# A change to a kernel

A Trainium2 kernel in raw Bass. Each change is traced through the code before it is run; then its result is given, and at the end why.

## The inputs

From the reference program:

~~~python
D_MODEL = 1024
BATCH = 1
SEQ = 128
DEPTH = 4
DEC_BATCH = 1
DEC_SEQ = 256
PAST_LEN = 128
GRID_W = 64
N_MIXERS = 3
N_HEADS = 16
N_KV_HEADS = 4
HEAD_DIM = 64
Q_PER_KV = N_HEADS // N_KV_HEADS
QKV_DIM = (N_HEADS + 2 * N_KV_HEADS) * HEAD_DIM
WINDOW = 128
BLOCK = 128
ROPE_THETA = 10000.0
MLA_HEADS = 16
MLA_Q_LORA = 384
MLA_KV_LORA = 256
MLA_NOPE = 64
MLA_ROPE = 32
MLA_V = 64
N_EXPERTS = 16
N_GROUPS = 4
EXPERTS_PER_GROUP = N_EXPERTS // N_GROUPS
TOP_K = 2
D_EXPERT = 256
EPS = 1e-6
N_LAYERS_A = (DEPTH + 2) // 3
N_LAYERS_B = (DEPTH + 1) // 3
N_LAYERS_C = DEPTH // 3
kernel_name = 'hybrid_dit_prefix_denoise_step'
~~~

The reference program's inputs, by name, type and shape:

~~~text
x_prompt: float32 [1, 128, 1024]
x_sample: float32 [1, 256, 1024]
cache_swa_k: float32 [1, 2, 128, 4, 64]
cache_swa_v: float32 [1, 2, 128, 4, 64]
cache_qkn_k: float32 [1, 1, 128, 4, 64]
cache_qkn_v: float32 [1, 1, 128, 4, 64]
cache_mla_ckv: float32 [1, 1, 128, 256]
cache_mla_kpe: float32 [1, 1, 128, 32]
c: float32 [1, 1024]
c_ctx: float32 [1024]
w_mod: float32 [4, 1024, 6144]
b_mod: float32 [4, 6144]
norm_mix: float32 [4, 1024]
norm_ffn: float32 [4, 1024]
swa_wqkv: float32 [2, 1024, 1536]
swa_wo: float32 [2, 1024, 1024]
swa_sink: float32 [2, 16]
qkn_wqkv: float32 [1, 1024, 1536]
qkn_wo: float32 [1, 1024, 1024]
qkn_qnorm: float32 [1, 64]
qkn_knorm: float32 [1, 64]
mla_wdq: float32 [1, 1024, 384]
mla_qnorm: float32 [1, 384]
mla_wuq: float32 [1, 384, 1536]
mla_wdkv: float32 [1, 1024, 288]
mla_kvnorm: float32 [1, 256]
mla_wukv: float32 [1, 256, 2048]
mla_wo: float32 [1, 1024, 1024]
w_router: float32 [1024, 16]
router_bias: float32 [16]
moe_w_gate: float32 [4, 16, 1024, 256]
moe_w_up: float32 [4, 16, 1024, 256]
moe_w_down: float32 [4, 16, 256, 1024]
final_norm: float32 [1024]
~~~

## The kernel

This version passes the check below. Parts that the changes do not touch are left out, as marked.

~~~python
from contextlib import ExitStack
import numpy as np
import concourse.bass as bass
from concourse import mybir
F32 = mybir.dt.float32
U32 = mybir.dt.uint32
ALU = mybir.AluOpType
ACT = mybir.ActivationFunctionType
AX = mybir.AxisListType
P = 128
D = 1024
KC = D // P
DEPTH = 4
KINDS = [0, 1, 2, 0]
STACK = [0, 0, 0, 1]
NB = 3
COND = [0, 1, 1]
NT = NB * P
H, G, DH = 16, 4, 64
E, DE = 16, 256
UC = 256
R = 8
TILE = 32
FIXED = 4
WIDE, NARROW = 3 * TILE, 2 * TILE
SIZES = [WIDE] * (2 * FIXED) + [NARROW] * (E - 2 * FIXED)
STARTS = [sum(SIZES[:i]) for i in range(E)]
SLOTS = sum(SIZES)
BLOCKS = SLOTS // P
LATE = 2
STORED = BLOCKS - LATE
FURTHER = NT - NARROW
PASSES = -(-FURTHER // P)
# ... lines 34 to 41 left out
MLA_Q, MLA_KV, ROPE, DQK = 384, 256, 32, 96
EPS = 1e-6
NEG = -2.0 ** 100
def host_constants():
# ... lines 46 to 54 left out
    masks = np.stack([np.where(c <= r, 0.0, NEG), np.where(c >= r, 0.0, NEG)], axis=1)
    first = np.tile(np.concatenate([np.arange(16, 0, -1), np.arange(4, 0, -1)])[None], (P, 1))
    out = dict(ident=np.eye(P), masks=masks.reshape(P, 2 * P), rope64=rope(64).reshape(P, 128),
# ... lines 58 to 60 left out
               erest=np.tile(FURTHER * np.arange(E)[None], (P, 1)),
               beyond=np.concatenate([r + P * np.arange(PASSES)[None],
# ... lines 63 to 70 left out
def mod_units(L):
    late = [("mod", L, v, q) for v in range(2, 6) for q in range(4)]
    early = [("mod", L + 1, v, q) for v in range(2) for q in range(4)] if L < DEPTH - 1 else []
    first = 0 if L == 0 else 2
# ... lines 75 to 78 left out
    units, at = {"first": late[:first]}, first
    for key, n in counts:
# ... lines 81 to 94 left out
def layer_units(L):
    mods, opened = mod_units(L), opened_units(L)
    units = list(mods["first"]) + [(name, L, u) for name, u in opened]
    for key in opened:
# ... lines 99 to 119 left out
def unit_ends():
    ends, now = {}, 0.0
    def pass_mods(units, now):
        for key in units:
# ... lines 124 to 127 left out
    for L in range(DEPTH):
        mods, opened = mod_units(L), opened_units(L)
# ... lines 130 to 148 left out
def plan_ring():
# ... lines 150 to 155 left out
        take(key, min(range(R), key=lambda s: free_at[s]))
# ... lines 157 to 159 left out
    for L in range(DEPTH):
        for key in layer_units(L):
            take_main(key)
        free_at[8:13] = [ends["heads", L]] * 5
        for key in moe_units(L):
# ... lines 165 to 171 left out
            elif name == "moe_d":
                take(key, min(DOWN, key=lambda s: free_at[s]))
    return place
def plan_jobs():
# ... lines 176 to 183 stand in the diff
                order += [(("norm", 2 * L, at, half), alt[half]) for half in range(2)]
            else:
                order += [((part, L, at, 0), alt[n % 2])]
        order += [((part, L, u, b), alt[b % 2]) for u in projections(L) for b in (1, 2)]
        if KINDS[L] < 2:
# ... lines 189 to 212 left out
    jobs, count = {}, {"v": 0, "a": 0, "p": 0, "w": 0}
    for n, (key, eng) in enumerate(order):
        count[eng] += 1
        jobs[key] = (n, eng, count[eng])
    by_index = [jobs[key] for key, _ in order]
    return jobs, by_index
def build(nc, A):
    ring_place = plan_ring()
    jobs, job_at = plan_jobs()
    ctx = ExitStack()
    with ctx:
        def sb(name, shape):
            return ctx.enter_context(nc.sbuf_tensor(name, shape, F32))
        def sem(name):
            return ctx.enter_context(nc.semaphore(name))
# ... lines 228 to 234 left out
        kT = sb("kT", [P, 4, 4 * P])
        gbc = sb("gbc", [P, 2, 2, D])
        kc = sb("kc", [P, 4, 2, DH])
        ident = sb("ident", [P, P])
        masks = sb("masks", [P, 2, P])
        rope64 = sb("rope64", [P, 2, 2, 32])
        rope32 = sb("rope32", [P, 2, 2, 16])
        first = sb("first", [P, 20])
        condT = sb("condT", [P, KC, 32])
        b_rows = sb("b_rows", [96, UC])
        m_out = sb("m_out", [P, 2, UC])
        m_in = sb("m_in", [32, 2, P])
        gT = sb("gT", [P, 67])
        modc = sb("modc", [P, 4, KC, 2])
        amul = sb("amul", [P, 2, KC, 2])
        wr = sb("wr", [P, KC, 32])
        quarters = sb("quarters", [P, E])
        slot_no = sb("slot_no", [P, LATE * P])
        rbias = sb("rbias", [P, E])
        gains = sb("gains", [P, 2, DH])
        kvg = sb("kvg", [P, MLA_KV])
        small = sb("small", [P, 128])
        sink = sb("sink", [P, 2, 2, H])
# ... lines 258 to 262 left out
        before = sb("before", [P, P])
        ones = sb("ones", [P, P])
        ebase = sb("ebase", [P, E])
        ecap = sb("ecap", [P, E])
        start_of = sb("start_of", [P, E])
        cap_of = sb("cap_of", [P, E])
# ... lines 269 to 273 left out
        erest = sb("erest", [P, E])
        beyond = sb("beyond", [P, 2 * PASSES])
# ... lines 276 to 280 left out
        wk_early = sb("wk_early", [P, 2, NB])
# ... lines 282 to 284 left out
        over_f = sb("over_f", [1, 2 * DEPTH + 3])
# ... lines 286 to 289 left out
        h_slots = nc.dram_tensor("h_slots", [SLOT_ROWS, D], F32).ap()
# ... lines 291 to 296 left out
        y_first = [gbc[:, 0, b, :] for b in range(2)] + [work[:, 3 * KC * UC:3 * KC * UC + D]]
        y_sum = [xn[:, b, :] for b in range(NB)]
# ... lines 299 to 301 left out
        COMB = [(0, 1), (2, 3), (4, 5)]
# ... lines 303 to 319 left out
        xT = squares[:, 1536:3584].rearrange("p (s k n) -> p s k n", s=2, k=KC)
        ov_w = [Vw[:, 0:2048].rearrange("p (k n) -> p k n", k=KC), Vw[:, 2048:4096].rearrange("p (k n) -> p k n", k=KC),
                work[:, 0:2048].rearrange("p (k n) -> p k n", k=2)]
# ... lines 323 to 329 stand in the diff
        bank = [ctx.enter_context(nc.psum_tensor(f"bank{i}", [P, 512], F32)) for i in range(8)]
        slot_full = [sem(f"slot_full{s}") for s in range(13)]
        slot_used = [sem(f"slot_used{s}") for s in range(13)]
        bank_full, freed_v, freed_a = sem("bank_full"), sem("freed_v"), sem("freed_a")
        const_in, cond_in, x_in, cache_in, cols_ready, out_done = (sem(s) for s in
            ("const_in", "cond_in", "x_in", "cache_in", "cols_ready", "out_done"))
        gate_in, y_in = [sem("gate_in0"), sem("gate_in1")], [sem(f"y_in{b}") for b in range(NB)]
# ... lines 337 to 340 left out
        sumsq, rstd_ready, xn_ready, wo_mul, x_mixed, x_moe_v = (sem(s) for s in
# ... lines 342 to 352 left out
        rows_ready, wk_ready, over_ready, h_out, xT_full, xT_a, xT_v, zero_set, zeroed, held_ready = (sem(s) for s in
# ... lines 354 to 362 left out
        late_ready, late_turned, lateT_ready, cols_turned, comb_full, comb_used = (sem(s) for s in
            ("late_ready", "late_turned", "lateT_ready", "cols_turned", "comb_full", "comb_used"))
        def job_bank(key):
            return bank[jobs[key][0] % 4]
        def wait_bank_free(pe, key):
            n = jobs[key][0]
            if n >= 4:
                _, eng, cnt = job_at[n - 4]
                pe.wait_ge(freed[eng], cnt)
        def wait_bank_full(eng, key):
            eng.wait_ge(bank_full, jobs[key][0] + 1)
# ... lines 374 to 383 left out
        def unit(key):
# ... lines 385 to 407 left out
        SW = {0: 0, 3: 1}
# ... lines 409 to 457 left out
        def further_passes(eng, L, step, after=None, blocks=None, ahead=None):
# ... lines 459 to 473 left out
        def turn_act(act, n, slot):
            act.wait_ge(acT_full, n + 1)
            nc.scalar.copy(actT[:, slot], bank[2][:, 0:2 * P].rearrange("p (c n) -> p c n", c=2)).then_inc(acT_ready, 1)
# ... lines 477 to 479 left out
        def load_all(eng, pairs, done):
            for dst, src in pairs:
                eng.dma_start(dst, src).then_inc(done, 16)
        block = ctx.enter_context(nc.Block())
        @block.sync
        def _(sp):
            def fill(key, src, dst_cols, shape):
                slot, before = ring_place[key]
                sp.wait_ge(slot_used[slot], before + 1)
                dst = unit(key)[:, 0:dst_cols]
                sp.dma_start(dst.rearrange("p (k n) -> p k n", k=shape), src).then_inc(slot_full[slot], 16)
            def cols(w, n0, n):
                return w[:, n0:n0 + n].rearrange("(k p) n -> p k n", p=P)
# ... lines 493 to 508 left out
            for L in range(DEPTH):
                s = STACK[L]
                for key in layer_units(L):
                    name, u = key[0], key[-1]
                    if name == "mod":
                        fill_mod(key)
# ... lines 515 to 527 stand in the diff
                    elif name == "dkv":
                        n = (256, 32)[u]
                        fill(key, cols(A["mla_wdkv"][s], u * 256, n), KC * n, KC)
                    elif name == "uq":
                        fill(key, cols(A["mla_wuq"][s], u * 512, 512), 3 * 512, 3)
# ... lines 533 to 537 left out
                for key in moe_units(L):
                    if key == ("moe_g", L, 3):
                        sp.wait_ge(g_in[1], 16 * (BLOCKS // 2 * L + 1))
# ... lines 541 to 563 left out
        def _(pool):
            chain = [0]
            def link(ins):
                chain[0] += 1
                ins.then_inc(p_chain, 1)
                pool.wait_ge(p_chain, chain[0])
            def rms_power(ss, out, n, done):
                link(nc.gpsimd.tensor_scalar(out, ss, 1.0 / n, EPS, ALU.mult, ALU.add))
                nc.gpsimd.tensor_tensor(out, out, exponent(out), ALU.pow).then_inc(done, 1)
# ... lines 573 to 580 left out
            def load_gate(L, g):
                v = (2, 5)[g]
                wait_mod_stored(pool, L, v)
                for c in range(2):
                    pool.dma_start(gbc[:, g, c, :].rearrange("p (t n) -> p t n", t=4),
                                   m_all[mod_at(L, v), :, c, :].partition_broadcast(P)).then_inc(gate_in[g], 16)
# ... lines 587 to 596 left out
            nc.gpsimd.memset(zeros, 0.0).then_inc(zero_set, 1)
            pool.sem_inc(ys_free, 2)
            pool.sem_inc(ov_done, 1)
# ... lines 600 to 605 stand in the diff
                return bass.IndirectOffsetOnAxis(ap=ap, axis=0)
            def norm_power(n, b):
                pool.wait_ge(sumsq, 3 * n + b + 1)
                rms_power(small[:, b:b + 1], small[:, 4 + b:5 + b], D, rstd_ready)
            nsq = 0
            for L in range(DEPTH):
# ... lines 612 to 614 left out
                if L > 0:
                    pool.wait_ge(x_moe_v, 3 * L)
# ... lines 617 to 639 left out
                else:
                    pool.wait_ge(roped_v, ROPED[L] - 1)
                    pool.dma_start(A["state_mla_ckv"][0, s], ckv[:, 0, 0:256]).then_inc(states, 16)
# ... lines 643 to 648 stand in the diff
                        g = 12 * L + 4 * b + u
                        pool.wait_ge(wo_mul, g + 1)
                        xs = x[:, b, u * UC:(u + 1) * UC]
                        nc.gpsimd.tensor_tensor(xs, xs, wo_tmp[:, g % 4, :], ALU.add).then_inc(x_mixed, 1)
                    norm_power(2 * L + 1, b)
                pool.wait_ge(x_mixed, 12 * L + 12)
# ... lines 655 to 662 stand in the diff
                                                     bounds_check=last_slot, oob_is_err=False).then_inc(h_out, 16)
                pool.wait_ge(h_out, 96 * (L + 1))
                def block_in(blk):
                    if blk > 2:
                        pool.wait_ge(xT_full, BLOCKS * L + blk - 1)
# ... lines 668 to 670 left out
                def block_out(blk):
                    pool.wait_ge(y_a, BLOCKS * L + blk + 2)
                    pool.wait_ge(y_v, BLOCKS * L + blk + 2)
# ... lines 674 to 679 left out
                if L > 0:
                    pool.wait_ge(comb_full, 6 * L)
                    pool.sem_inc(ys_free, LATE)
# ... lines 683 to 692 left out
                for b in range(NB):
                    for k, dst in enumerate((y_first, y_sum)):
                        nc.gpsimd.indirect_dma_start(dst[b], None, y_slots, rows_at(row_of[:, k, b:b + 1]),
                                                     bounds_check=last_stored, oob_is_err=False).then_inc(y_in[b], 16)
# ... lines 697 to 715 left out
            pool.wait_ge(comb_used, 3 * DEPTH - 1)
            pool.dma_start(gbc[:, 0, 0, :], A["final_norm"].partition_broadcast(P)).then_inc(x_in, 16)
            for b in range(NB):
                norm_power(2 * DEPTH, b)
            for b in range(NB):
                pool.wait_ge(xn_ready, 3 * 2 * DEPTH + b + 1)
# ... lines 722 to 724 left out
            pool.wait_ge(states, 32 * DEPTH)
        @block.scalar
        def _(act):
            chain = [0]
            def link(ins):
                chain[0] += 1
                ins.then_inc(a_chain, 1)
                act.wait_ge(a_chain, chain[0])
            def free(ins):
                ins.then_inc(freed_a, 1)
# ... lines 735 to 741 left out
            def norm_in(n, b):
                if n == 0:
                    act.wait_ge(x_in, 32)
                elif n % 2:
                    act.wait_ge(x_mixed, 12 * (n // 2) + 4 * b + 4)
                else:
                    act.wait_ge(x_moe_v, 3 * (n // 2 - 1) + b + 1)
                nc.scalar.activation(scaled[n % 2][b], x[:, b, :], ACT.Square,
                                     accum_out=small[:, b:b + 1]).then_inc(sumsq, 1)
# ... lines 751 to 759 left out
            def mods_out(units):
                for key in mods_done(units):
# ... lines 762 to 766 left out
                    nc.scalar.copy(m_out[:, at % 2, :], bank[6 + at % 2][:, 0:UC]).then_inc(mod_copied, 1)
# ... lines 768 to 808 stand in the diff
                        if kind == 1 and u < 5:
                            wait_evacuated(act, *[("qkv", L, u, b) for b in range(NB)])
# ... lines 811 to 815 left out
                else:
                    evacuate(*[("lat", L, u, b) for u in range(4) for b in (1, 2)])
                    wait_evacuated(act, *[("lat", L, u, b) for u in range(4) for b in range(NB)])
                    for b in range(NB):
                        nc.scalar.activation(squares[:, 448 * b:448 * b + 384], ql[:, b, :], ACT.Square, scale=384 ** -0.5,
                                             accum_out=small[:, 8 + b:9 + b])
                        last = nc.scalar.activation(kT[:, b, 0:256], ckv[:, b, 0:256], ACT.Square,
                                                    scale=256 ** -0.5, accum_out=small[:, 11 + b:12 + b])
                    last.then_inc(lat_sq, 1)
# ... lines 825 to 829 left out
                    for u in range(2):
                        evacuate(*[("V", L, u, kb) for kb in range(4)])
                        mods_out(mods["ukv", u])
                if kind == 2:
                    act.wait_ge(states, 32 * (L + 1))
                qscale = (DH if kind < 2 else DQK) ** -0.5
# ... lines 836 to 843 stand in the diff
                        if key[0] == "kT":
                            evacuate(key)
# ... lines 846 to 875 left out
                    def spread_rden(j):
# ... lines 877 to 880 left out
                        nc.scalar.copy(r_bc[:, j % 2, :], bank[7][:, 0:NT]).then_inc(r_copied, 1)
# ... lines 882 to 911 left out
                def first_half(blk):
# ... lines 913 to 915 left out
                    nc.scalar.copy(ys[:, blk % 2, 0:512], bank[4][:, :]).then_inc(y_a, 1)
                turned_rows(BLOCKS * L, 0)
                for blk in range(BLOCKS):
# ... lines 919 to 924 left out
                    nc.scalar.activation(sil[:, slot, :], bank[slot][:, 0:DE], ACT.Silu).then_inc(sil_full, 1)
# ... lines 926 to 937 left out
                def step(n, q, e):
                    act.wait_ge(ov_au_full, n + 1)
                    nc.scalar.activation(sil[:, 0, :], bank[0][:, 0:DE], ACT.Silu).then_inc(ov_sil, 1)
# ... lines 941 to 948 left out
        def _(dve):
            V_ = nc.vector
            chain = [0]
            def link(ins):
                chain[0] += 1
                ins.then_inc(v_chain, 1)
                dve.wait_ge(v_chain, chain[0])
            def free(ins):
                ins.then_inc(freed_v, 1)
# ... lines 958 to 964 left out
            def norm_scale(n, b):
                dve.wait_ge(rstd_ready, 3 * n + b + 1)
                V_.tensor_scalar(scaled[n % 2][b], x[:, b, :], small[:, 4 + b:5 + b], None,
                                 ALU.mult).then_inc(xn_ready, 1)
# ... lines 969 to 975 left out
            def gather_up(L, b):
                dve.wait_ge(y_in[b], 32 * (L + 1))
                for half in range(2):
                    cols = slice(half * 512, (half + 1) * 512)
                    dve.wait_ge(comb_full, 6 * L + 2 * b + half + 1)
                    link(V_.scalar_tensor_tensor(out=y_first[b][:, cols], in0=y_first[b][:, cols],
                                                 scalar=wk_early[:, 0, b:b + 1], in1=bank[COMB[b][half]][:, :],
                                                 op0=ALU.mult, op1=ALU.add))
                    ins = V_.scalar_tensor_tensor(out=y_sum[b][:, cols], in0=y_sum[b][:, cols],
                                                  scalar=wk_early[:, 1, b:b + 1], in1=y_first[b][:, cols],
                                                  op0=ALU.mult, op1=ALU.add)
                    if half == 0:
# ... lines 988 to 993 stand in the diff
            V_.memset(wr[:, :, E:32], 0.0).then_inc(wr_ready, 1)
            link(V_.memset(condT[:, :, :], 0.0))
            for key, dst, n in (("cond", condT[:, :, 0:2].rearrange("p k c -> p c k"), 16), ("gains", gT[:, :], 67)):
# ... lines 997 to 1027 stand in the diff
                    free(V_.tensor_copy(cols, job_bank(key)[:, 0:32].rearrange("p (a c h) -> p a h c", c=2, h=2)))
                    dve.wait_ge(freed_v, jobs[key][2])
                g = gT[:, 32 * s + 8 * L:32 * s + 8 * L + 8].unsqueeze(2).to_broadcast([P, KC, 2])
                V_.scalar_tensor_tensor(out=amul[:, s], in0=modc[:, 2 * s + 1], scalar=1.0, in1=g,
# ... lines 1032 to 1074 left out
            def places(L):
# ... lines 1076 to 1078 left out
                dve.wait_ge(freed_v, jobs[key][2])
# ... lines 1080 to 1105 left out
            def slot_rows(L, picks):
# ... lines 1107 to 1109 left out
                dve.wait_ge(freed_v, jobs[key][2])
# ... lines 1111 to 1119 left out
                for b in range(NB):
                    last = V_.tensor_scalar(first_of[:, b, :], slot_no[:, 0:P], row_f[:, 0, b:b + 1], None, ALU.is_equal)
                link(last)
                for b in range(NB):
                    last = V_.scalar_tensor_tensor(out=first_of[:, b, :], in0=slot_no[:, 0:P],
                                                   scalar=row_f[:, 1, b:b + 1], in1=first_of[:, b, :],
                                                   op0=ALU.is_equal, op1=ALU.add)
                last.then_inc(first_ready, 1)
            def late_rows(L):
# ... lines 1129 to 1132 left out
                for b in range(NB):
                    for k in range(2):
                        last = V_.tensor_scalar(late[k][:, b, :], slot_no[:, :], row_late[:, k, b:b + 1],
# ... lines 1136 to 1149 left out
            def overflow(L):
# ... lines 1151 to 1158 left out
                link(V_.scalar_tensor_tensor(out=over_f[0:1, DEPTH + L + 1:DEPTH + L + 2], in0=over_f[0:1, L:L + 1],
                                             scalar=float(STEPS), in1=over_f[0:1, DEPTH + L:DEPTH + L + 1],
                                             op0=ALU.mult, op1=ALU.add))
                V_.tensor_copy(over[:, :], over_f[:, :]).then_inc(over_ready, 1)
            for L in range(DEPTH):
                kind = KINDS[L]
# ... lines 1165 to 1170 stand in the diff
                        norm_out(2 * L, at)
                        if at == 0 and L > 0:
# ... lines 1173 to 1183 stand in the diff
                        heads = 4 if u < 4 else 8
                        dve.wait_ge(head_sq, i + 1)
# ... lines 1186 to 1209 left out
                else:
# ... lines 1211 to 1214 left out
                    for b in range(NB):
# ... lines 1216 to 1219 left out
                        last = V_.tensor_copy(kpe[:, b, 64:96], ckv[:, b, 256:288])
# ... lines 1221 to 1229 left out
                    for j in range(4):
                        last = V_.tensor_copy(kT[64:96, j, :], job_bank(key)[64:96, :])
# ... lines 1232 to 1239 left out
                def maxima(j, half):
                    for odd in range(2):
                        h, key = 2 * j + odd, ("S", L, j, half, odd)
                        wait_bank_full(dve, key)
                        for b, c0, w in PARTS[half]:
                            last = V_.tensor_reduce(neg_max[:, h, b:b + 1], job_bank(key)[:, c0:c0 + w], AX.X, ALU.max,
                                                    negate=True)
                        if kind == 0:
                            link(last)
                            at = neg_max[:, h, 2 * half:2 + half]
                            last = V_.tensor_scalar(at, at, sink[:, SW[L], 1, h:h + 1], None, ALU.min)
                        last.then_inc(max_ready, 1)
# ... lines 1252 to 1267 left out
                def finish_pair(j):
                    n = L * 8 + j
                    dve.wait_ge(o_full, n + 1)
                    dve.wait_ge(r_copied, n + 1)
                    V_.tensor_tensor(oT[:, j, :], bank[6][:, 0:NT], r_bc[:, j % 2, :], ALU.mult).then_inc(o_ready, 1)
# ... lines 1273 to 1280 stand in the diff
                        if key[0] == "kT":
                            evacuate(key)
# ... lines 1283 to 1301 left out
                for b in range(NB):
                    for u in range(4):
# ... lines 1304 to 1312 left out
                        V_.tensor_tensor(wo_tmp[:, g % 4, :], job_bank(key)[:, 0:UC],
                                         gbc[:, 0, COND[b], u * UC:(u + 1) * UC], ALU.mult).then_inc(wo_mul, 1)
# ... lines 1315 to 1331 left out
                def second_half(blk):
# ... lines 1333 to 1337 left out
                    V_.tensor_copy(ys[:, blk % 2, 512:1024], bank[5][:, :]).then_inc(y_v, 1)
                turned_rows(BLOCKS * L, 0)
                for blk in range(BLOCKS):
# ... lines 1341 to 1348 left out
                    if blk == 2:
                        late_rows(L)
# ... lines 1351 to 1359 stand in the diff
                                     ALU.add).then_inc(ov_chain, 1)
                    dve.wait_ge(ov_chain, n * 5 + 1)
                    V_.tensor_tensor(ov_f[:, 1:2], beyond[:, bass.ds(q, 1)], ov_f[:, 0:1], ALU.min).then_inc(ov_chain, 1)
# ... lines 1363 to 1375 left out
                    for half in range(2):
                        last = V_.tensor_copy(xT[:, 0, 4 * half:4 * half + 4, :],
                                              bank[6 + half][:, :].rearrange("p (k n) -> p k n", k=4))
                    last.then_inc(ov_xT_ready, 1)
# ... lines 1380 to 1383 left out
                    for half in range(2):
                        last = V_.tensor_copy(ys[:, 0, half * 512:(half + 1) * 512], bank[4 + half][:, :])
                    last.then_inc(ov_y, 1)
                def save(gone):
                    dve.wait_ge(x_moe_v, 3 * L + 1)
                    dve.wait_ge(comb_full, 6 * (L + 1))
                    for b in (1, 2):
                        for half in range(2):
                            cols = slice(half * 512, (half + 1) * 512)
                            last = V_.tensor_copy(ov_kept[b - 1][:, cols], bank[COMB[b][half]][:, :])
                    last.then_inc(ov_sum, 3)
                    dve.wait_ge(ov_sum, dve.snap(gone + 3))
                    dve.sem_inc(ov_kept_done, 1)
                def add_beyond(gone):
# ... lines 1398 to 1401 left out
                    for b in range(NB):
                        y, gate = ov_first[b], gbc[:, 1, COND[b], :]
# ... lines 1404 to 1408 left out
                        V_.tensor_tensor(y, y, gate, ALU.mult).then_inc(ov_sum, 3)
# ... lines 1410 to 1412 left out
                    for b in (1, 2):
                        for half in range(2):
                            cols = slice(half * 512, (half + 1) * 512)
                            last = V_.tensor_copy(bank[COMB[b][half]][:, :], ov_kept[b - 1][:, cols])
                    last.then_inc(ov_sum, STEPS - 42)
                    dve.wait_ge(ov_sum, dve.snap(gone + STEPS))
# ... lines 1419 to 1435 stand in the diff
            def done(ins):
                ins.then_inc(bank_full, 1)
            def wait_unit(key):
                slot, before = ring_place[key]
                pe.wait_ge(slot_full[slot], 16 * (before + 1))
# ... lines 1441 to 1460 left out
            def mods(units):
                for key in units:
                    mod_unit(key)
            def project(key, ukey, lhs, kcs, n):
# ... lines 1465 to 1469 left out
                done(ins)
            pe.wait_ge(cond_in, 16 * 7)
            pe.wait_ge(raw_silu, 1)
# ... lines 1473 to 1480 stand in the diff
                pe.wait_ge(mod_cols_in, 16 * (2 * L + s))
                done(pe.transpose(job_bank(key)[:, 0:32], m_in[:, s, :], ident[0:32, 0:32]))
            def norm_turn(n, b):
                pe.wait_ge(xn_ready, 3 * n + b + 1)
                for half in range(2):
                    key = ("norm", n, b, half)
                    wait_bank_free(pe, key)
                    for k in range(4):
                        at = (4 * half + k) * P
                        ins = pe.transpose(job_bank(key)[:, k * P:(k + 1) * P], scaled[n % 2][b][:, at:at + P],
                                           ident[:, :])
                    done(ins)
            def turned_norm(n, *blocks):
                wait_evacuated(pe, *[("norm", n, b, half) for b in blocks for half in range(2)])
# ... lines 1495 to 1512 stand in the diff
                    elif kind < 2:
                        wait_unit(("qkv", L, at))
                        project(("qkv", L, at, 0), ("qkv", L, at), hT, KC, UC)
# ... lines 1516 to 1614 left out
                def spread_rden(j):
# ... lines 1616 to 1619 left out
                    for b in range(NB):
                        for odd in range(2):
                            ins = mm(bank[7][odd * DH:(odd + 1) * DH, b * P:(b + 1) * P],
                                     rden[:, 2 * j + odd, b:b + 1].to_broadcast([P, DH]), ident[:, :], True, True)
# ... lines 1624 to 1629 stand in the diff
                    pe.wait_ge(roped_v, ROPED[L])
                    pe.wait_ge(cache_in, 16 * (3, 6, 0, 11)[L])
# ... lines 1632 to 1647 left out
                for heads in CHUNKS[L]:
                    if kind == 2:
# ... lines 1650 to 1667 left out
                        wait_evacuated(pe, *[(w, L, h) for h in heads for w in ("qT", "kT")])
                    else:
                        wait_evacuated(pe, *[("qT", L, p) for p in range(8)], *[("kT", L, g) for g in range(G)])
# ... lines 1671 to 1686 left out
                for b in range(NB):
                    for u in range(4):
                        if b == 0:
                            wait_unit(("wo", L, u))
# ... lines 1691 to 1820 left out
                def turn_columns():
                    pe.wait_ge(mod_cols_in, 16 * (2 * (L + 1)))
                    pe.wait_ge(lateT_ready, 2 * (L + 1))
                    pe.transpose(bank[3][:, 256:288], m_in[:, 0, :], ident[0:32, 0:32]).then_inc(cols_turned, 1)
# ... lines 1825 to 1831 stand in the diff
                        for j in range(LATE):
                            n = BLOCKS * (L + 1) - LATE + j
                            pe.wait_ge(y_a, n + 2)
                            pe.wait_ge(y_v, n + 2)
                            ins = mm(bank[COMB[b][half]][:, :], lateT[:, b * LATE + j, :],
                                     ys[:, n % 2, half * 512:(half + 1) * 512], j == 0, j == LATE - 1)
                        ins.then_inc(comb_full, 1)
# ... lines 1839 to 1858 left out
                def step(n, q, e):
# ... lines 1860 to 1866 left out
                    gate_up(xT[:, 0], bank[0], ov_w).then_inc(ov_au_full, 1)
# ... lines 1868 to 1873 left out
    ins = ["x_prompt", "x_sample", "cache_swa_k", "cache_swa_v", "cache_qkn_k", "cache_qkn_v", "cache_mla_ckv",
           "cache_mla_kpe", "c", "c_ctx", "w_mod", "b_mod", "norm_mix", "norm_ffn", "swa_wqkv", "swa_wo", "swa_sink",
           "qkn_wqkv", "qkn_wo", "qkn_qnorm", "qkn_knorm", "mla_wdq", "mla_qnorm", "mla_wuq", "mla_wdkv",
           "mla_kvnorm", "mla_wukv", "mla_wo", "w_router", "router_bias", "moe_w_gate", "moe_w_up", "moe_w_down",
           "final_norm"]
# ... lines 1879 to 1887 left out
    arrays, A = {}, {}
# ... lines 1889 to 1892 left out
        A[name] = nc.dram_tensor(f"in_{name}", a.shape, mybir.dt.from_np(a.dtype), kind="ExternalInput").ap()
    for name, shape in outs.items():
        A[name] = nc.dram_tensor(f"out_{name}", shape, F32, kind="ExternalOutput").ap()
# ... lines 1896 to 1898 left out
~~~

## The check

Each version is built for the chip and then run in the instruction-level simulator with its race detector on. The run must end, and the outputs must be finite and agree with the reference within bounds. A version can fail by a data race, a semaphore race, a deadlock, NaN or inf, wrong values, a read of memory that it has not written, or a refusal by the build. The simulator fills memory that was never written with NaN and refuses most reads of bytes that still belong to an earlier tile. The race detector takes semaphore waits and drains, with what follows from them, as order. Queue order serves between TensorE's matmuls and transposes, except in the row-tile case below; on another engine it does not order a compute instruction's write after an earlier compute instruction's read, whatever the distance. It also counts as data races, when nothing orders them, two engines on one PSUM bank and 32-partition quadrant, reads included; two matmuls from different row tiles of one tiling mode into one bank and quadrant; and two Pool instructions in which different Q7 cores both read or both write the same 16 partitions, the cores being counted from each operand's start partition. A wait on an engine's compute instruction covers its earlier compute instructions. Most reads of SBUF or PSUM bytes last written under another tensor's name are refused, padding included.

## Change 1, to the kernel above

~~~diff
--- before.py
+++ after.py
@@ -176,8 +176,6 @@
     order = [("cond", "v"), ("gains", "v")]
     alt = "va"
     for L in range(DEPTH):
-        if L == 0:
-            order += [(("modc", L, 0), "v")]
         part = "qkv" if KINDS[L] < 2 else "lat"
         for n, (what, at) in enumerate(opening(L)):
             if what == "norm":
@@ -323,7 +321,7 @@
         ov_kept = [xn[:, 0, :], gbc[:, 0, 0, :]]
         ov_first = [V[:, b, :] for b in range(NB)]
         ov_second = [work[:, 3072 + b * D:3072 + (b + 1) * D] for b in range(NB)]
-        zeros = kT[:, :, :].rearrange("p a n -> p (a n)")[:, 0:D]
+        zeros = gbc[:, 1, 1, :]
         first_of = kT[:, :, :].rearrange("p a n -> p (a n)")[:, D:D + NB * P].rearrange("p (b n) -> p b n", b=NB)
         rt = kT[:, :, :].rearrange("p a n -> p (a n)")[:, 0:12 * NB * E].rearrange(
             "p (a b e) -> p a b e", a=12, b=NB)
@@ -515,13 +513,13 @@
                     elif name == "qkv":
                         w = A["swa_wqkv" if KINDS[L] == 0 else "qkn_wqkv"][s]
                         fill(key, cols(w, u * UC, UC), KC * UC, KC)
-                        if L == 0 and u == 5:
+                    elif name == "wo":
+                        w = A[("swa_wo", "qkn_wo", "mla_wo")[KINDS[L]]][s]
+                        fill(key, cols(w, u * UC, UC), KC * UC, KC)
+                        if L == 0 and u == 3:
                             sp.wait_ge(zero_set, 1)
                             for blk in range(BLOCKS):
                                 sp.dma_start(h_slots[blk * P:(blk + 1) * P, :], zeros).then_inc(zeroed, 16)
-                    elif name == "wo":
-                        w = A[("swa_wo", "qkn_wo", "mla_wo")[KINDS[L]]][s]
-                        fill(key, cols(w, u * UC, UC), KC * UC, KC)
                     elif name == "dq":
                         n = (256, 128)[u]
                         fill(key, cols(A["mla_wdq"][s], u * 256, n), KC * n, KC)
@@ -600,6 +598,20 @@
             pool.wait_ge(cond_in, 16 * 7)
             pool.dma_start(x[:, 0, :], A["x_prompt"][0]).then_inc(x_in, 16)
             pool.dma_start(x[:, 1:3, :], A["x_sample"][0].rearrange("(b p) d -> p b d", p=P)).then_inc(x_in, 16)
+            load_all(pool, ((masks[:, :, :], A["masks"].rearrange("p (a n) -> p a n", a=2)),
+                       (rope64[:, :, :, :], A["rope64"].rearrange("p (a c n) -> p a c n", a=2, c=2)),
+                       (rope32[:, :, :, :], A["rope32"].rearrange("p (a c n) -> p a c n", a=2, c=2)),
+                       (first[:, :], A["first"]),
+                       (before[:, :], A["before"]), (ebase[:, :], A["ebase"]), (ecap[:, :], A["ecap"]),
+                       (erest[:, :], A["erest"]), (beyond[:, :], A["beyond"]),
+                       (wr[:, :, 0:E], A["w_router"].rearrange("(k p) e -> p k e", p=P)),
+                       (quarters[:, :], A["quarters"]), (slot_no[:, :], A["slot_no"]),
+                       (rbias[:, :], A["router_bias"].partition_broadcast(P)),
+                       (gains[:, 0, :], A["qkn_qnorm"][0].partition_broadcast(P)),
+                       (gains[:, 1, :], A["qkn_knorm"][0].partition_broadcast(P)),
+                       (kvg[:, :], A["mla_kvnorm"][0].partition_broadcast(P)),
+                       (sink[:, 0, 0, :], A["swa_sink"][0].partition_broadcast(P)),
+                       (sink[:, 1, 0, :], A["swa_sink"][1].partition_broadcast(P))), const_in)
             last_slot, last_stored = pool.to_reg(SLOT_ROWS - 1), pool.to_reg(STORED * P - 1)
             last_beyond = pool.to_reg(E * FURTHER - 1)
             def rows_at(ap):
@@ -643,6 +655,8 @@
                     pool.dma_start(A["state_mla_kpe"][0, s], kpe[:, 0, 64:96]).then_inc(states, 16)
                 load_gate(L, 0)
                 load_columns(L, 1)
+                if L == 0:
+                    pool.wait_ge(zeroed, 16 * BLOCKS)
                 load_gate(L, 1)
                 for b in range(NB):
                     for u in range(4):
@@ -655,8 +669,6 @@
                 pool.wait_ge(states, 32 * (L + 1))
                 wait_evacuated(pool, *[("hrow", L, b, half) for b in range(NB) for half in range(2)])
                 pool.wait_ge(rows_ready, L + 1)
-                if L == 0:
-                    pool.wait_ge(zeroed, 16 * BLOCKS)
                 for b in range(NB):
                     for k in range(2):
                         nc.gpsimd.indirect_dma_start(h_slots, rows_at(row_of[:, k, b:b + 1]), xn[:, b, :], None,
@@ -768,41 +780,32 @@
                     act.wait_ge(mod_copied, at + 1)
                     act.dma_start(m_all[at].rearrange("t r n -> (t r) n"), m_out[:, at % 2, :])\
                        .then_inc(mod_stored[at % 2], 16)
-            load_all(act, ((masks[:, :, :], A["masks"].rearrange("p (a n) -> p a n", a=2)),
-                       (rope64[:, :, :, :], A["rope64"].rearrange("p (a c n) -> p a c n", a=2, c=2)),
-                       (rope32[:, :, :, :], A["rope32"].rearrange("p (a c n) -> p a c n", a=2, c=2)),
-                       (first[:, :], A["first"]),
-                       (before[:, :], A["before"]), (ebase[:, :], A["ebase"]), (ecap[:, :], A["ecap"]),
-                       (erest[:, :], A["erest"]), (beyond[:, :], A["beyond"]),
-                       (wr[:, :, 0:E], A["w_router"].rearrange("(k p) e -> p k e", p=P)),
-                       (quarters[:, :], A["quarters"]), (slot_no[:, :], A["slot_no"]),
-                       (rbias[:, :], A["router_bias"].partition_broadcast(P)),
-                       (gains[:, 0, :], A["qkn_qnorm"][0].partition_broadcast(P)),
-                       (gains[:, 1, :], A["qkn_knorm"][0].partition_broadcast(P)),
-                       (kvg[:, :], A["mla_kvnorm"][0].partition_broadcast(P)),
-                       (sink[:, 0, 0, :], A["swa_sink"][0].partition_broadcast(P)),
-                       (sink[:, 1, 0, :], A["swa_sink"][1].partition_broadcast(P))), const_in)
             act.sem_inc(acT_ready, 1)
             act.sem_inc(y_a, 1)
             act.sem_inc(xT_a, 1)
             act.sem_inc(ov_y_full, 1)
             act.wait_ge(cond_in, 16 * 7)
             nc.scalar.activation(raw[0:16, 0:P], raw[0:16, 0:P], ACT.Silu).then_inc(raw_silu, 1)
+            wait_bank_full(act, "gains")
+            for b in range(NB):
+                norm_in(0, b)
             mods_out([("mod", 0, 0, 3), ("mod", 0, 1, 3)])
             for L in range(DEPTH):
                 kind, s, mods = KINDS[L], STACK[L], mod_units(L)
                 part = "qkv" if kind < 2 else "lat"
-                norm_in(2 * L, 0)
+                if L > 0:
+                    norm_in(2 * L, 0)
                 for n, (what, at) in enumerate(opening(L)):
                     if what == "unit":
                         evacuate((part, L, at, 0))
-                        if n == 1:
+                        if n == 1 and L > 0:
                             norm_in(2 * L, 2)
                         continue
                     norm_out(2 * L, at)
                     if at == 0:
                         mods_out(mods["first"])
-                        norm_in(2 * L, 1)
+                        if L > 0:
+                            norm_in(2 * L, 1)
                 if kind < 2:
                     for i, u in enumerate(QKV_ORDER):
                         evacuate(*[("qkv", L, u, b) for b in (1, 2)])
@@ -836,8 +839,6 @@
                 for heads in CHUNKS[L]:
                     keys = ([("qT", L, p) for p in range(8)] + [("kT", L, g) for g in range(G)] if kind < 2 else
                             [("kT", L, h) for h in heads] + [("qT", L, h) for h in heads])
-                    if L == 0:
-                        act.wait_ge(zeroed, 16 * BLOCKS)
                     for key in keys:
                         if not mine(key, "a"):
                             continue
@@ -988,6 +989,23 @@
                         link(ins)
                 ins.then_inc(comb_used, 1)
                 dve.wait_ge(comb_used, 3 * L + b + 1)
+            def gather_last(b):
+                dve.wait_ge(y_in[b], 32 * DEPTH)
+                gate = gbc[:, 1, COND[b], :]
+                link(V_.tensor_scalar(y_first[b], y_first[b], wk_early[:, 0, b:b + 1], None, ALU.mult))
+                link(V_.scalar_tensor_tensor(out=y_sum[b], in0=y_sum[b], scalar=wk_early[:, 1, b:b + 1], in1=y_first[b],
+                                             op0=ALU.mult, op1=ALU.add))
+                link(V_.tensor_tensor(y_sum[b], y_sum[b], gate, ALU.mult))
+                link(V_.tensor_tensor(x[:, b, :], x[:, b, :], y_sum[b], ALU.add))
+            def add_last(b):
+                for half in range(2):
+                    cols = slice(half * 512, (half + 1) * 512)
+                    dve.wait_ge(comb_full, 6 * (DEPTH - 1) + 2 * b + half + 1)
+                    ins = V_.tensor_tensor(y_sum[b][:, cols], bank[COMB[b][half]][:, :], gbc[:, 1, COND[b], cols],
+                                           ALU.mult)
+                ins.then_inc(comb_used, 1)
+                dve.wait_ge(comb_used, 3 * (DEPTH - 1) + b + 1)
+                V_.tensor_tensor(x[:, b, :], x[:, b, :], y_sum[b], ALU.add).then_inc(x_moe_v, 1)
             def add_gated(L, b):
                 link(V_.tensor_tensor(y_sum[b], y_sum[b], gbc[:, 1, COND[b], :], ALU.mult))
                 V_.tensor_tensor(x[:, b, :], x[:, b, :], y_sum[b], ALU.add).then_inc(x_moe_v, 1)
@@ -997,31 +1015,31 @@
                 wait_bank_full(dve, key)
                 src = job_bank(key)[:, 0:n]
                 free(V_.tensor_copy(dst, src.rearrange("p (c k) -> p c k", c=2) if n == 16 else src))
-            dve.wait_ge(const_in, 16 * 18)
-            for w in range(2):
-                V_.tensor_scalar(sink[:, w, 1, :], sink[:, w, 0, :], -1.0, None, ALU.mult)
             dve.sem_inc(act_full, 2)
             dve.sem_inc(y_v, 1)
             dve.sem_inc(xT_v, 1)
-            link(V_.memset(over_f[:, :], 0.0))
-            V_.tensor_copy(start_of[:, 0:FIXED], ebase[:, 0:FIXED])
-            link(V_.tensor_copy(cap_of[:, 0:FIXED], ecap[:, 0:FIXED]))
+            V_.memset(over_f[:, :], 0.0)
+            def constants():
+                dve.wait_ge(const_in, 16 * 18)
+                for w in range(2):
+                    V_.tensor_scalar(sink[:, w, 1, :], sink[:, w, 0, :], -1.0, None, ALU.mult)
+                V_.tensor_copy(start_of[:, 0:FIXED], ebase[:, 0:FIXED])
+                link(V_.tensor_copy(cap_of[:, 0:FIXED], ecap[:, 0:FIXED]))
             def mod_columns(L, s):
                 cols = modc[:, 2 * s:2 * s + 2].rearrange("p v (t h) c -> p (v t) h c", h=2)
                 if s == 0 and L > 0:
-                    dve.wait_ge(cols_turned, L)
+                    dve.wait_ge(cols_turned, L + 1)
                     V_.tensor_copy(cols, bank[3][:, 256:288].rearrange("p (a c h) -> p a h c", c=2, h=2))\
                         .then_inc(cols_ready, 1)
-                    dve.wait_ge(cols_ready, L)
+                    dve.wait_ge(cols_ready, L + 1)
                 elif s == 0:
-                    key = ("modc", 0, 0)
-                    wait_bank_full(dve, key)
+                    dve.wait_ge(cols_turned, 1)
                     for v in range(2):
                         last = V_.tensor_copy(modc[:, v].rearrange("p (t h) c -> p h t c", h=2),
-                                              job_bank(key)[:, 2 * v * P:2 * (v + 1) * P].rearrange(
+                                              bank[5][:, 2 * v * P:2 * (v + 1) * P].rearrange(
                                                   "p (h t r) -> p h t r", h=2, t=4)[:, :, :, 0:2])
-                    free(last)
-                    dve.wait_ge(freed_v, jobs[key][2])
+                    last.then_inc(cols_ready, 1)
+                    dve.wait_ge(cols_ready, 1)
                 else:
                     key = ("modc", L, s)
                     wait_bank_full(dve, key)
@@ -1165,6 +1183,8 @@
                 part = "qkv" if kind < 2 else "lat"
                 norm_scale(2 * L, 0)
                 if L == 0:
+                    norm_scale(0, 1)
+                    norm_scale(0, 2)
                     mod_columns(0, 0)
                 for n, (what, at) in enumerate(opening(L)):
                     if what == "norm":
@@ -1173,11 +1193,13 @@
                             add_gated(L - 1, 1)
                     elif mine((part, L, at, 0), "v"):
                         evacuate((part, L, at, 0))
-                    if what == "unit" and n % 3 == 1 and n < 6:
+                    if what == "unit" and n % 3 == 1 and n < 6 and L > 0:
                         norm_scale(2 * L, n // 3 + 1)
                     if n == 1 and L > 0:
                         gather_up(L - 1, 2)
                         add_gated(L - 1, 2)
+                if L == 0:
+                    constants()
                 if kind < 2:
                     def normalise(i, u):
                         hv, sq = unit_heads(u)
@@ -1273,8 +1295,6 @@
                 for heads in CHUNKS[L]:
                     keys = ([("qT", L, p) for p in range(8)] + [("kT", L, g) for g in range(G)] if kind < 2 else
                             [("kT", L, h) for h in heads] + [("qT", L, h) for h in heads])
-                    if L == 0:
-                        dve.wait_ge(zeroed, 16 * BLOCKS)
                     for key in keys:
                         if not mine(key, "v"):
                             continue
@@ -1351,9 +1371,15 @@
                     if blk == 6 and L < DEPTH - 1:
                         mod_columns(L + 1, 0)
                 second_half(BLOCKS - 1)
-                gather_up(L, 0)
+                if L < DEPTH - 1:
+                    gather_up(L, 0)
                 dve.wait_ge(gate_in[1], 32 * (L + 1))
-                add_gated(L, 0)
+                if L < DEPTH - 1:
+                    add_gated(L, 0)
+                else:
+                    for b in range(NB):
+                        gather_last(b)
+                    add_last(0)
                 def step(n, q, e):
                     dve.wait_ge(ov_done, n + 1)
                     V_.tensor_scalar(ov_f[:, 0:1], load[:, bass.ds(e, 1)], -1.0, None,
@@ -1419,17 +1445,16 @@
                     dve.sem_inc(ov_restored, 1)
                 further_passes(dve, L, step, add_beyond, ahead=save)
                 dve.sem_inc(mixed, 1)
-                gather_up(L, 1)
+                if L < DEPTH - 1:
+                    gather_up(L, 1)
             def final(b):
                 dve.wait_ge(rstd_ready, 3 * 2 * DEPTH + b + 1)
                 V_.scalar_tensor_tensor(out=xn[:, b, :], in0=x[:, b, :], scalar=small[:, 4 + b:5 + b],
                                         in1=gbc[:, 0, 0, :], op0=ALU.mult, op1=ALU.mult).then_inc(xn_ready, 1)
-            add_gated(DEPTH - 1, 1)
+            add_last(1)
+            add_last(2)
             dve.wait_ge(x_in, 48)
-            final(0)
-            gather_up(DEPTH - 1, 2)
-            add_gated(DEPTH - 1, 2)
-            for b in (1, 2):
+            for b in range(NB):
                 final(b)
         @block.tensor
         def _(pe):
@@ -1473,8 +1498,6 @@
             done(pe.transpose(job_bank("cond")[:, 0:16], raw[0:16, 0:P], ident[0:16, 0:16]))
             done(pe.transpose(job_bank("gains")[:, 0:67], raw[0:67, P:2 * P], ident[0:67, 0:67]))
             wait_evacuated(pe, "cond", "gains")
-            mods([("mod", 0, v, q) for v in range(2) for q in range(4)])
-            pe.wait_ge(const_in, 16 * 18)
             def mod_columns(L, s):
                 key = ("modc", L, s)
                 wait_bank_free(pe, key)
@@ -1495,18 +1518,21 @@
             for L in range(DEPTH):
                 kind = KINDS[L]
                 if L == 0:
-                    key = ("modc", 0, 0)
-                    wait_bank_free(pe, key)
+                    mods([("mod", 0, 0, q) for q in range(4)])
+                    mods([("mod", 0, 1, q) for q in range(3)])
+                    norm_turn(0, 0)
+                    mods([("mod", 0, 1, 3)])
                     for v in range(2):
                         pe.wait_ge(mod_copied, v + 1)
                         for h in range(2):
                             at = (2 * v + h) * P
-                            ins = pe.transpose(job_bank(key)[:, at:at + P], m_out[:, v, h * P:(h + 1) * P], ident[:, :])
-                    done(ins)
+                            ins = pe.transpose(bank[5][:, at:at + P], m_out[:, v, h * P:(h + 1) * P], ident[:, :])
+                    ins.then_inc(cols_turned, 1)
                 mod_of = mod_units(L)
                 for what, at in opening(L):
                     if what == "norm":
-                        norm_turn(2 * L, at)
+                        if L > 0 or at > 0:
+                            norm_turn(2 * L, at)
                         if at == 0:
                             mods(mod_of["first"])
                             turned_norm(2 * L, 0)
@@ -1624,6 +1650,8 @@
                     ins.then_inc(r_full, 1)
                 if L > 0:
                     pe.wait_ge(comb_used, 3 * L)
+                else:
+                    pe.wait_ge(const_in, 16 * 18)
                 if kind < 2:
                     if kind == 1:
                         pe.wait_ge(qk_ready, 5)
@@ -1825,7 +1853,7 @@
                 def add_late(b):
                     if b == 0:
                         pe.wait_ge(lateT_ready, 2 * (L + 1))
-                        pe.wait_ge(cols_ready, min(L + 1, DEPTH - 1))
+                        pe.wait_ge(cols_ready, min(L + 2, DEPTH))
                         pe.wait_ge(act_full, BLOCKS * (L + 1) + 2)
                         pe.wait_ge(acT_ready, BLOCKS * (L + 1) + 1)
                     for half in range(2):
~~~

### Trace

1. The hunks in order.
 - plan_jobs drops job ("modc",0,0), so later job numbers fall by one.
 - `zeros` moves from kT to gbc[:,1,1,:].
 - The SP zero fill of h_slots moves from after qkv u=5 to after wo u=3.
 - Pool takes over 18 constant loads (const_in) from ACT.
 - Pool's wait on zeroed moves ahead of load_gate(0,1); the ACT and DVE zeroed waits before the kT evacuations go.
 - ACT runs norm_in(0,b) for all b early, behind wait_bank_full "gains".
 - gather_last and add_last are new and serve layer 3.
 - DVE delays the constants, issues norm_scale(0,0..2) first, and reads first-layer columns from bank 5. cols_turned and cols_ready shift by one.
 - PE puts norm_turn(0,0) inside the mods, transposes into bank 5, and waits for const_in before the layer 0 heads. add_late's cols_ready count changes.

2. Job numbering. cond is 0, gains 1, and the block 0 norm halves 2 and 3, in banks 2 and 3. `if n >= 4` asks nothing of them. PE issues them in that order, so bank_full reads 1, 2, 3, 4 as wait_bank_full expects. The mods between them use banks 6 and 7 (`bank[6 + at % 2]`). Could the shift make a later job meet a comb bank? At a layer boundary the first job waits `xn_ready, 3 * n + b + 1`, raised by norm_scale(2L,0). That stands on the DVE queue after gather_up(L-1,0) and gather_up(L-1,1), whose `comb_used` waits cover banks 0 to 3. This holds for any rotation.

3. zeros. Pool memsets gbc[:,1,1] and raises zero_set. SP waits `zero_set, 1` and issues BLOCKS DMAs on zeroed. Pool waits 16*BLOCKS and only then overwrites gbc[:,1] in load_gate(0,1). The scatter into h_slots is later on Pool, so it remains behind that wait. With kT no longer the source, the ACT and DVE evacuations need no such wait. Did anything need zeros in kT? The memset reached only 1024 of kT's 2048 columns, that is g=0 and 1. Groups 2 and 3 worked without it, so the printed use does not lean on it.

4. Can Pool's earlier zeroed wait lock? It needs SP to reach wo u=3. That fill needs a ring slot freed by an earlier unit; PE frees such units while consuming the layer. Printed PE needs from Pool before wo include const_in, cache_in and rstd, all issued earlier. The wo stage needs gate_in[0] and x_mixed; load_gate(0,0) precedes the wait, and groups 0 to 3 have four wo_tmp slots. The exact ring assignment is left out. No printed cycle exists.

5. Constants. The tuple counts masks, rope64, rope32, first, before, ebase, ecap, erest, beyond, wr, quarters, slot_no, rbias, gains twice, kvg, sink twice: 18, matching `16 * 18`. wr[:,:,0:E] is disjoint from DVE's memset of E:32. DVE calls constants() after the opening and before head work; PE waits before the heads. ident is already used by the cond transpose, ahead of the old const_in wait, so it belongs to another load. over_f's memset lost its link. Its next use is overflow(L), and link() inside constants() waits on a later DVE instruction, which covers the memset and the sink writes.

6. Early norms. ACT's Square writes scaled[0][b], possibly over raw. ACT first waits for bank_full 2, which follows both transposes that read raw. The raw Silu precedes them through raw_silu. Then sumsq 1, 2, 3 lead to Pool's rstd 1, 2, 3 and DVE's xn_ready 1, 2, 3. ACT puts all three norms before mods_out, so DVE reaching mod_columns after three norm_scales does not depend on the mods. Might scaled[0][1] or [0][2] share bytes with opening results? The old order wrote them after some evacuations, which would have destroyed those results, so the longer lifetime is safe by that reasoning.

7. Bank 5. PE transposes four 128-column blocks: at = 0, 128, 256, 384, ending at 512 fp32, exactly 2 KiB. The last increments cols_turned to 1. DVE waits 1, copies v=0 and 1, and raises cols_ready to 1. Before PE continues to projections, turned_norm waits on the norm evacuations, including a DVE one queued behind these reads; later PE writes to bank 5 are therefore ordered. m_out is safe too: ACT's next copy needs mod results that PE issues after the transposes, and the Trainium skill's TensorE page gives in-order matmul completion.

8. Shifted counts. turn_columns runs for L=0,1,2, making cols_turned 2, 3, 4. mod_columns(L+1,0) waits 2, 3, 4 and raises cols_ready to the same. add_late waits min(L+2,4): 2, 3, 4, 4. All agree. A cols_ready wait in lines left out cannot be judged.

9. Layer 3 sums. gather_last(b) waits y_in[b] at 128: two gathers times 16 times four layers. Pool's printed loop issues all six gathers with no wait between blocks, so gather_last(2) before add_last(0) does not wait on itself. wk_early is read without the old comb_full wait. Is that a DVE read after write without order? late_rows runs at blk 2, and the stores gathered from wait on later y_v increments, so y_in follows those writes. Each gather_last operation is linked. The algebra is x + gate*early + gate*comb, the same sum regrouped in fp32.

10. add_last. For b=0 it waits comb_full 19 and 20, for b=1 21 and 22, for b=2 23 and 24. y_sum was last read by the linked x add, so overwriting it is ordered. comb_used reaches 10, 11, 12; its wait covers both halves before the x add. Only one PSUM input appears per instruction. The gate is covered by gate_in[1] at 128.

11. Overflow and ending. save waits `x_moe_v, 3 * L + 1` = 10, raised by add_last(0), so xn[:,0] and gbc[:,0,0] are free to hold saved sums. Blocks 1 and 2 were already consumed from y_first and y_sum, and restored banks are waited for through ov_sum before add_last(1). Pool loads final_norm at comb_used 11, after all y_first reads. ACT needs x_moe_v 10, 11, 12; DVE gives all before final(0), so Pool's three norm_power calls can finish. final(b) overwrites xn[:,b] only after rstd_ready, downstream of the last x add.

12. Every followed count and reuse closes. The riskiest new access is gather_last's early use of gathered rows and wk_early, closed by `dve.wait_ge(y_in[b], 32 * DEPTH)`; next is bank 5, closed by cols_turned and the evacuation waits. The remaining doubt lies in omitted aliases, ring places and waits. The forecast is a pass.

Verdict before the run: it passes the check (chance of passing: 83 in 100).

### Result

The version passed the check.

## Why change 1 passed

A near version produced NaN or inf:

~~~text
NonfiniteError: h_slots has 101376 nan elements, 77.34375%
~~~

From that version to this one:

~~~diff
--- before.py
+++ after.py
@@ -322,5 +322,5 @@
         ov_first = [V[:, b, :] for b in range(NB)]
         ov_second = [work[:, 3072 + b * D:3072 + (b + 1) * D] for b in range(NB)]
-        zeros = kT[:, :, :].rearrange("p a n -> p (a n)")[:, 0:D]
+        zeros = gbc[:, 1, 1, :]
         first_of = kT[:, :, :].rearrange("p a n -> p (a n)")[:, D:D + NB * P].rearrange("p (b n) -> p b n", b=NB)
         rt = kT[:, :, :].rearrange("p a n -> p (a n)")[:, 0:12 * NB * E].rearrange(
@@ -514,11 +514,11 @@
                         w = A["swa_wqkv" if KINDS[L] == 0 else "qkn_wqkv"][s]
                         fill(key, cols(w, u * UC, UC), KC * UC, KC)
-                        if L == 0 and u == 5:
-                            sp.wait_ge(zero_set, 1)
-                            for blk in range(STORED, BLOCKS):
-                                sp.dma_start(h_slots[blk * P:(blk + 1) * P, :], zeros).then_inc(zeroed, 16)
                     elif name == "wo":
                         w = A[("swa_wo", "qkn_wo", "mla_wo")[KINDS[L]]][s]
                         fill(key, cols(w, u * UC, UC), KC * UC, KC)
+                        if L == 0 and u == 3:
+                            sp.wait_ge(zero_set, 1)
+                            for blk in range(BLOCKS):
+                                sp.dma_start(h_slots[blk * P:(blk + 1) * P, :], zeros).then_inc(zeroed, 16)
                     elif name == "dq":
                         n = (256, 128)[u]
@@ -656,4 +656,6 @@
                 load_gate(L, 0)
                 load_columns(L, 1)
+                if L == 0:
+                    pool.wait_ge(zeroed, 16 * BLOCKS)
                 load_gate(L, 1)
                 for b in range(NB):
@@ -668,6 +670,4 @@
                 wait_evacuated(pool, *[("hrow", L, b, half) for b in range(NB) for half in range(2)])
                 pool.wait_ge(rows_ready, L + 1)
-                if L == 0:
-                    pool.wait_ge(zeroed, 16 * LATE)
                 for b in range(NB):
                     for k in range(2):
@@ -840,6 +840,4 @@
                     keys = ([("qT", L, p) for p in range(8)] + [("kT", L, g) for g in range(G)] if kind < 2 else
                             [("kT", L, h) for h in heads] + [("qT", L, h) for h in heads])
-                    if L == 0:
-                        act.wait_ge(zeroed, 16 * LATE)
                     for key in keys:
                         if not mine(key, "a"):
@@ -1298,6 +1296,4 @@
                     keys = ([("qT", L, p) for p in range(8)] + [("kT", L, g) for g in range(G)] if kind < 2 else
                             [("kT", L, h) for h in heads] + [("qT", L, h) for h in heads])
-                    if L == 0:
-                        dve.wait_ge(zeroed, 16 * LATE)
                     for key in keys:
                         if not mine(key, "v"):
~~~

The easiest place to break was the moved zero fill. Only chosen rows of `h_slots` are scattered, while `SIZES` is fixed: eight of 96 and eight of 64 give 1280 rows, so `BLOCKS` is 10. Rows that receive no token keep whatever the fill left. The passing version covers all of them with `for blk in range(BLOCKS)` and has Pool wait `zeroed, 16 * BLOCKS`, that is 160, before `load_gate(0, 1)` reuses the source and before the later scatter.

The near version fills `range(STORED, BLOCKS)`, blocks 8 and 9 only, and waits `16 * LATE`, 32. Blocks 0 to 7 keep the simulator's NaN wherever the scatter wrote nothing. The message fits one block of 128 by 1024: 101376 / 131072 = 77.34375%, which is 99 rows of NaN and 29 finite. The finite rows are likely the scattered ones. The message names no instruction; the reader is likely the load of a stored block, whose line is left out. The deciding rule, that never-written memory is NaN, comes from the stated check and agrees with the message.

On a chip. No chip run of this version is shown, and a pass in the simulator leaves that open.

The trace in hindsight. The forecast was right. Step 3 followed the fill, its 16*BLOCKS wait and the later scatter, but never asked what unscattered rows would hold, so the near version's fault was only partly closed. Step 12 ranked `gather_last` as riskiest instead.

The counts in steps 5, 7, 8, 9, 10 and 11 recount correctly: 18 constants, 512 columns, `cols_ready` 2, 3, 4, 4, `y_in` 128, `comb_full` 19 to 24, `comb_used` 10 to 12.

Steps 4, 6, 8 and 9 leaned on left-out lines: ring places, the `scaled` aliases, calls of `turn_columns`, and where `wk_early` is written. The pass settles these doubts for the tested run in the simulator only.

To carry over. When a fill of a sparsely scattered DRAM buffer is moved or narrowed, check that it covers every block later read whole, that its wait counts every fill DMA, and that this wait precedes both the scatter and the reuse of the fill's source.
